# A change to a kernel

A Trainium2 kernel in raw Bass for eight cores. Each change is traced through the code before it is run; then its result is given, and at the end why.

## The inputs

From the reference program:

~~~python
D_MODEL = 1024
BATCH = 8
SEQ = 2048
DEPTH = 1
N_MEM = 256
CONV_DIM = 512
CONV_WIDTH = 31
N_HEADS = 8
N_KV_HEADS = 2
HEAD_DIM = 64
WINDOW = 128
BLOCK = 128
N_MEM_HEADS = 4
MEM_HEAD_DIM = 128
N_BUCKETS = 32
MAX_DISTANCE = 128
N_BRANCHES = 3
D_FF = int(math.ceil(8 * D_MODEL / 3 / 256)) * 256
DEEPNORM_ALPHA = (2 * DEPTH) ** 0.25
DEEPNORM_BETA = (8 * DEPTH) ** -0.25
LN_EPS = 1e-5
NEG_INF = -1e30
ATTN_Q_DIM = N_HEADS * HEAD_DIM
KV_DIM = N_KV_HEADS * HEAD_DIM
MEM_DIM = N_MEM_HEADS * MEM_HEAD_DIM
IN_WIDTHS = (2 * CONV_DIM, ATTN_Q_DIM, KV_DIM, KV_DIM, MEM_DIM, N_BRANCHES * D_MODEL)
IN_DIM = sum(IN_WIDTHS)
kernel_name = "hybrid_conv_window_gqa_memory_encoder"
def setup_inputs(seed: int = 0) -> dict:
    key = jax.random.key(seed)
    ks = jax.random.split(key, 24)
    f32 = jnp.float32
    L = DEPTH
    def nrm(k, shape, scale):
        return jax.random.normal(k, shape, f32) * scale
    beta = DEEPNORM_BETA
    return {
        "x": nrm(ks[0], (BATCH, SEQ, D_MODEL), 1.0),
        "mem": nrm(ks[1], (BATCH, N_MEM, D_MODEL), 1.0),
        "rel_bias": nrm(ks[2], (N_BUCKETS, N_HEADS), 0.5),
        "w_in": nrm(ks[3], (L, D_MODEL, IN_DIM), D_MODEL ** -0.5),
        "b_gate": nrm(ks[4], (L, N_BRANCHES * D_MODEL), 0.1),
        "conv_dw_w": nrm(ks[5], (L, CONV_WIDTH, CONV_DIM), CONV_WIDTH ** -0.5),
        "conv_dw_b": nrm(ks[6], (L, CONV_DIM), 0.02),
        "conv_ln_g": 1.0 + nrm(ks[7], (L, CONV_DIM), 0.02),
        "conv_ln_b": nrm(ks[8], (L, CONV_DIM), 0.02),
        "w_conv_out": nrm(ks[9], (L, CONV_DIM, D_MODEL), beta * CONV_DIM ** -0.5),
        "attn_sink": nrm(ks[10], (L, N_HEADS), 0.5),
        "w_attn_out": nrm(ks[11], (L, ATTN_Q_DIM, D_MODEL), beta * ATTN_Q_DIM ** -0.5),
        "w_mem_kv": nrm(ks[12], (L, D_MODEL, 2 * MEM_DIM), D_MODEL ** -0.5),
        "w_mem_out": nrm(ks[13], (L, MEM_DIM, D_MODEL), beta * MEM_DIM ** -0.5),
        "w_o": nrm(ks[14], (L, D_MODEL, D_MODEL), beta * D_MODEL ** -0.5),
        "ln1_g": 1.0 + nrm(ks[15], (L, D_MODEL), 0.02),
        "ln1_b": nrm(ks[16], (L, D_MODEL), 0.02),
        "w_ffn_in": nrm(ks[17], (L, D_MODEL, 2 * D_FF), D_MODEL ** -0.5),
        "w_ffn_out": nrm(ks[18], (L, D_FF, D_MODEL), beta * D_FF ** -0.5),
        "ln2_g": 1.0 + nrm(ks[19], (L, D_MODEL), 0.02),
        "ln2_b": nrm(ks[20], (L, D_MODEL), 0.02),
    }
~~~

## The kernel

This version passes the check below. Parts that the changes do not touch are left out, as marked.

~~~python
import math
import numpy as np
import concourse.bass as bass
import concourse.mybir as mybir
from concourse.bass_utils import run_bass_kernel_spmd
F32 = mybir.dt.float32
BF16 = mybir.dt.bfloat16
I32 = mybir.dt.int32
ALU = mybir.AluOpType
AF = mybir.ActivationFunctionType
D = 1024
T = 2048
NMEM = 256
IN_DIM = 5376
DFF = 2816
ALPHA = 2.0 ** 0.25
LN_EPS = 1e-5
KB = 1024
UW = T + 48
ORDER = (
    "wawawaawwawaaaawaawawwtamwawamtwwcmwaawuamcwtwcwawcmawcmmamcwawawcautwccamcuaacutwtwawmacmamwuwac"
    "cwcacwamccawwatwctwwacaagwaucwwacccaogmaggggcmoagacawgmccamtamgagcwoumcucwwcatwumcgacaawgcwmcaucc"
# ... lines 23 to 28 stand in the diff
        self.sem, self.n, self.by = nc.alloc_semaphore(name), 0, by
    def count(self, step):
        self.n += self.by
        self[step] = (self.sem, self.n)
        return self[step]
class Queue:
    def __init__(self, eng):
        self.eng, self.reached = eng, {}
    def wait_ge(self, sem, value):
        if self.reached.get(id(sem), 0) < value:
            self.reached[id(sem)] = value
            self.eng.wait_ge(sem, value)
class Plan:
# ... lines 42 to 46 left out
        self.bank, self.room, self.full, self.drained, self.behind = {}, {}, {}, {}, {}
# ... lines 48 to 51 left out
    def add(self, *step):
        self.steps.append(step)
        self.behind[step] = self.tail
        return step
# ... lines 56 to 76 left out
        self.drained[step] = (self.drained_sem[b], self.drained_n[b])
# ... lines 78 to 84 left out
def make_plan(nc):
    p = Plan(nc)
    sig = {}
    def signal(name, by=1):
        sig[name] = Signal(nc, name, by)
# ... lines 90 to 100 left out
    xsum = signal("token_sums")
# ... lines 102 to 113 left out
    have_u, taps_due = set(), []
# ... lines 115 to 126 left out
        at, cached[0] = cached[0], min(22, cached[0] + n)
# ... lines 128 to 168 left out
    def scores(n, kb):
# ... lines 170 to 175 left out
        freed[s] = prob_end.get(r)
# ... lines 177 to 203 left out
    def straight(items):
        for f in items:
# ... lines 206 to 234 left out
    for at, g in ((-12, lambda: xsum_step(0, 0)), (-9, lambda: xsum_step(0, 1)), (-6, lambda: wsum_step(1, 0)),
                  (-3, lambda: xsum_step(0, 2))):
# ... lines 237 to 272 left out
    tiles = [("V", i, "wide") for i in range(5)] + [("gb", i, gb_end[i]) for i in (3, 2, 1, 4)]
# ... lines 274 to 367 left out
        at = p.tail
        unit(3, 0, b, [lambda: wsum_step(3, b + 1, at)] if b < 2 else [])
    p.add("LOADWO")
    for tb in range(2):
        p.add("X", tb)
    w1sum = signal("ffn_weight_sums")
    st = signal("row_squares")
    mean = signal("row_means")
    var = signal("row_variance_terms")
    rs = signal("row_rstd")
    ln1 = signal("ln1_rows")
    x1b = signal("ln1_rows_bf16")
# ... lines 380 to 395 stand in the diff
        unit(3, 1, b, [lambda: fold_w1(b)] if b < 2 else [])
    tail = held.pop()
    uth.count(p.add("TH12", tail))
    gated(("GT12", tail), tail, 0, 1, ("O12", tail), place["P6", tail])
    ends = {"wide": wide_end, "dp2": dp2_end, "gates": p.tail, "merged": gsum["GT12", tail]}
    w1_end[2] = w1_end[3] = ends["gates"]
    p.add("X", 2)
    p.add("LN1T", 1)
    for tb in range(3, 16):
        p.add("X", tb)
        if tb == 5:
            load_w1(2)
    load_w1(3)
# ... lines 409 to 423 left out
    def lines(t, lo, hi):
        if lo <= t - 3 < hi:
            x1b.count(p.add("LNB", t - 3))
        if lo <= t - 4 < hi:
            p.fill(p.add("XT", t - 4))
        if lo <= t < hi:
            st.count(p.add("LNQ", t))
            rows_small(t)
        if lo <= t - 4 < hi:
            s = p.add("XTE", t - 4)
            p.drain(s, p.bank["XT", t - 4])
    def rows(t, lo, hi):
        if lo <= t - 2 < hi:
            scale(t - 2)
        if lo <= t - 1 < hi:
            center(t - 1)
    def chain(t, lo, hi):
        store_rows()
        lines(t, lo, hi)
        rows(t, lo, hi)
    def token_sums(P):
        for i in range(4):
            fsum.count(p.add("FSUM", P, i))
    T_end = {}
    begun = set()
    silu12 = []
    def f1(u, prev, fill=lambda: None, part=None, extra=lambda: None):
        new = u is not None and ("A1", u) not in begun
        if u is not None:
            load_w1(u + 2)
            up, n = u % 2, u % 22 // 2 % 2
            key = ("u",) if up else ("g", n)
        if new:
# ... lines 457 to 459 left out
            freed[s] = T_end.get((key, 0))
        if prev is not None:
# ... lines 462 to 465 left out
            freed[s] = T_end.get("22")
# ... lines 467 to 474 left out
        if prev is not None:
# ... lines 476 to 478 left out
            extra()
            fill()
        if part == "head":
            return
        if u is not None and ("A6", u) not in begun:
# ... lines 484 to 488 left out
            freed[s] = T_end.get((key, 1))
            if not up:
                silu.count(s)
        if prev is not None:
            s = p.add("A4", prev)
# ... lines 494 to 497 left out
            else:
                silu.count(s)
                freed[s] = T_end.get("21")
            fill()
            s = p.add("A3", prev)
            p.fill(s, onto=z)
            w1_end[prev % 4] = p.full[s]
# ... lines 505 to 512 left out
        if u is not None and part is None:
            fold_w1(u + 2)
    for tb in range(16):
        if tb == 15:
            ends["ffn"] = p.tail
            f1(0, None, part="head")
        p.fill(p.add("WO", tb), 2)
        if tb == 15:
            f1(0, None, part="second")
        s = p.add("WOH", tb)
        p.bank[s] = p.bank["WO", tb]
        p.full[s] = p.full["WO", tb]
        p.tail = p.full[s]
        if tb == 13:
            token_sums(0)
        s = p.add("LNH", tb)
        p.drain(s, p.bank["WO", tb], 2)
        if tb == 7:
            fold_w1(2)
# ... lines 532 to 535 left out
    for u in range(22):
        t = 10 + u // 2
        load_w1(u + 2)
        store_rows()
        f1(u, u - 1 if u else None, extra=(lambda: rows(t, 8, 16)) if u % 2 else lambda: None)
# ... lines 541 to 544 left out
    def f2_part(tb, n):
        i = got.get(tb, 0)
# ... lines 547 to 554 left out
    def drain_f1(u, tb):
        f1(None, u, lambda: f2_part(tb, 5))
    ln2r = signal("ln2_rows")
    form = signal("w2_sums")
    asum = signal("ffn_activation_sums")
    vr2 = signal("ln2_variance")
    part2 = signal("ln2_scaled")
    cent = signal("ln2_centered")
    def load_hb(tb):
        p.add("HB", tb)
    def small(tb):
        vr2.count(p.add("L2S", tb))
        rs.count(("L2S", tb))
    def center2(tb):
        cent.count(p.add("L2C", tb))
# ... lines 570 to 577 stand in the diff
            f2_part(tb, at - got.get(tb, 0))
            f()
        f2_part(tb, 44)
# ... lines 581 to 632 stand in the diff
    def square(tb, h):
        st.count(p.add("PQ", tb, h))
    def pair_row(tb, i, parts):
        ln2r.count(p.add("PR", tb, i, parts))
        p.add("OSTP", tb, i, parts)
    def pair_rows(tb, parts=1):
        return ([lambda i=i: cent.count(p.add("PC", tb, i, parts)) for i in range(parts)] +
                [lambda i=i: pair_row(tb, i, parts) for i in range(parts)])
    def f2_pair(tb, todo, counts):
        last = tb == 14
        a, b = tb, tb + 1
        def filler(i):
            for _ in range(counts[i]):
                if todo:
                    todo.pop(0)()
# ... lines 648 to 671 left out
        product("B6", x, keep=True)
# ... lines 673 to 676 left out
        if not last:
# ... lines 678 to 682 left out
            product("B4", x)
        else:
            p3()
            filler(4)
            stats2(a)
            cent.count(p.add("PC", a, 0, 1))
            p7()
            s = p.add("B8", tb)
            p.drain(s, x)
            part2.count(p.add("PA", a))
            ln2r.count(("PA", a))
            p.add("OSTP", a, 0, 1)
            product("B4")
        square(b, 0)
        while todo:
# ... lines 698 to 704 stand in the diff
    f2_pair(14, todo, counts)
    for f in pair_rows(15, 2):
        f()
    return p, sig, place, freed, ends
def build_nc():
    nc = bass.Bass("TRN2", target_bir_lowering=False)
    def din(name, shape):
        return nc.dram_tensor(name, list(shape), F32, kind="ExternalInput").ap()
    x_d = din("x", [T, D])
    xt_d = din("xt", [128, 4, 8, 512])
    memt_d = din("memt", [128, 8, NMEM])
    rbp_d = din("rbp", [32, 8])
    sinkp_d = din("sinkp", [1, 8])
# ... lines 718 to 729 left out
    w_o_d = din("w_o", [128, 8, D])
    w_f1_d = din("w_f1", [22, 128, 4, 4, 128])
    w_f2_d = din("w_f2", [128, 22, D])
    ln1_d = din("ln1", [2, D])
    ln2_d = din("ln2", [2, D])
    out_d = nc.dram_tensor("out", [T, D], F32, kind="ExternalOutput").ap()
# ... lines 736 to 738 left out
    y_d = nc.dram_tensor("y_scratch", [T, D], F32, kind="Internal").ap()
    ARENA = nc.alloc_sbuf_tensor("arena", [128, int(203.75 * KB) // 2], BF16)
    def V(kb, shape, dt=BF16, p0=0):
        esz = 2 if dt == BF16 else 4
        n = 1
        for s in shape[1:]:
            n *= s
        off = int(round(kb * KB))
        a = ARENA[p0:p0 + shape[0], off // 2: off // 2 + (n * esz) // 2]
        if dt != BF16:
            a = a.bitcast(dt)
        if len(shape) >= 3:
            names = "abcdefg"[:len(shape) - 1]
            pat = "p (" + " ".join(names) + ") -> p " + " ".join(names)
            a = a.rearrange(pat, **{nm: shape[i + 1] for i, nm in enumerate(names[:-1])})
        return a
# ... lines 755 to 810 left out
    geb = V(149, [8, 512])
    Brev = V(155.75, [128, 8, 384])
    merged = [V(54, [128, 2, T]), V(116.5, [128, 2, T]), V(124.5, [128, 2, T]), V(132.5, [128, 2, T])]
    wgs = [V(o, [128, 3, 4, 4, 128]) for o in (32, 175.75)]
    wos = [V(48, [128, 3, 4, 256]), V(187.75, [128, 3, 4, 256])]
    gb = [V(44 + 2 * i, [128, 512], F32) for i in range(2)] + [V(62 + 2 * i, [128, 512], F32) for i in range(3)]
    wide = [V(o, [128, 512], F32) for o in (168.5, 170.5, 197.75, 199.75, 201.75)]
    WSLOT = ((0, 1), (3, 2))
    xh = xT.rearrange("p (q i) k t -> p q i k t", q=2)
    SG = [V(140.5, [128, 3, 4, 512]), V(156.5, [128, 3, 4, 512])]
    WS = {(dp, b): V(o, [128, 3, 4, 128]) for dp, at in ((1, (152.5, 172.5, 193.75)), (2, (152.5, 172.5, 193.75)), (3, (48, 172.5, 51)))
          for b, o in enumerate(at)}
    w_o_sb = V(140.5, [128, 8, D])
# ... lines 824 to 830 stand in the diff
    T1 = {0: V(11, [128, 5, 512]), 5: V(66, [128, 2, 512]), 7: V(168.5, [128, 4, 512])}
    T2 = V(156.5, [128, 11, 512])
    T4 = V(174.5, [128, 11, 512])
    SP = [V(32 + 8.25 * i, [128, 3, 11, 128]) for i in range(2)]
    J0, J1 = V(116.5, [128, 20, 1024]), V(54, [128, 2, 1024])
    SA = V(156.5, [128, 3, 4, 512])
    x1b = [V(62 + 2 * i, [128, D]) for i in range(3)]
    w2 = [V(68 + 2 * j, [128, D]) for j in range(22)]
    actT = [V(116.5 + 2 * j, [128, 1024]) for j in range(20)] + [V(54, [128, 1024]), V(56, [128, 1024])]
    w1s = [V(o, [128, 7, 4, 128]) for o in (32, 39, 46, 186.5)]
    TU = [V(168.5 + 2 * i, [128, 512], F32) for i in range(3)]
    TG = [V(174.5 + 2 * i, [128, 512], F32) for i in range(6)]
    junk = V(201.75, [128, D])
    def tile(at):
        return (wide if at[0] == "V" else gb)[at[1]]
    def halves(P, A):
        return [A[:, P, i, 4 * j:4 * j + 4, :] for i in range(2) for j in range(2)]
    def unit_parts(u):
        n = u % 22 // 2 % 2
# ... lines 850 to 857 stand in the diff
    L, H = slice(0, 512), slice(512, 1024)
    def w2_blocks(lo, hi):
        return [W2[:, 11 * k + lo:11 * k + hi, 512 * n:512 * n + 512] for k in range(2) for n in range(2)]
    p, sig, place, freed, ends = make_plan(nc)
    full, drained, room, bank, behind = p.full, p.drained, p.room, p.bank, p.behind
    landed = {}
    def lands(sem, *keys, n=1):
        for key in keys:
            landed_n[id(sem)] = landed_n.get(id(sem), 0) + 16 * n
            landed[key] = (sem, landed_n[id(sem)])
    landed_n = {}
    bias_in, small_in = nc.alloc_semaphore("bias_in"), nc.alloc_semaphore("small_in")
    lands(bias_in, "bias", n=2)
    lands(small_in, "small", n=5)
    block_in = [nc.alloc_semaphore(f"block_in{i}") for i in range(16)]
    row_in = [nc.alloc_semaphore(f"row_in{i}") for i in range(16)]
    for i in range(8):
        lands(block_in[i], ("glu", i // 2, i % 2))
        lands(block_in[8 + i], ("xt", i // 2, i % 2))
    for i in range(16):
        lands(row_in[i], ("u", i // 4, i % 4), ("x", i), ("y", i))
    for name in ("wq", "wkv", "wqm", "memt", "wmk0", "wmk1", "bias_out", "bias_rev", "wo", "ln1t0", "ln1t1", "ln2t0", "ln2t1"):
        lands(nc.alloc_semaphore(name + "_in"), name)
    taps_in = [nc.alloc_semaphore(f"taps_in{i}") for i in range(3)]
    for i in range(16):
        lands(taps_in[i % 3], ("taps", i), n=4)
    wg_in = [[nc.alloc_semaphore(f"wg_in{r}{b}") for b in range(3)] for r in range(2)]
    wout_in = [nc.alloc_semaphore(f"wout_in{r}") for r in range(2)]
    for dp in range(4):
        for b in range(3):
            lands(wg_in[dp % 2][b], ("wg", dp, b), n=1 if dp else 4)
        lands(wout_in[dp % 2], ("wout", dp), n=1 if dp else 3)
    cache_in = nc.alloc_semaphore("w1_cached")
    lands(cache_in, "w1_cached", n=sum(s[0] == "CACHE" for s in p.steps))
    w1_in = [nc.alloc_semaphore(f"w1_in{i}") for i in range(4)]
    for u in range(44):
        lands(w1_in[u % 4], ("w1", u))
    w2_in = [nc.alloc_semaphore(f"w2_in{i}") for i in range(11)]
    for i in range(11):
        lands(w2_in[i], ("w2", i), n=2)
    hb_in = [nc.alloc_semaphore(f"hb_in{i}") for i in range(8)]
# ... lines 899 to 905 stand in the diff
    for name in ("ident_f", "eps", "msk", "ones", "pads", "vones", "vm_ones"):
        consts.count(name)
    tables = Signal(nc, "tables")
    for name in ("ident", "ident4", "bgate", "cvec", "geb", "taps", "expB"):
        tables.count(name)
    sinks = Signal(nc, "sinks")
    sinks.count("esink")
    dve_step = nc.alloc_semaphore("dve_step")
    act_step = nc.alloc_semaphore("act_step")
    pool_step = nc.alloc_semaphore("pool_step")
    def tensor_program():
        pe = Queue(nc.tensor)
# ... lines 918 to 948 left out
        for s in p.steps:
# ... lines 950 to 1104 left out
            elif kind in ("P1", "P2", "P3", "P4", "P5", "P6", "P7"):
# ... lines 1106 to 1109 left out
                xs = sig["token_sums"]
# ... lines 1111 to 1157 left out
            elif kind in ("A1", "A2", "A3", "A4", "A5", "A6", "A7"):
                u = at[0]
                P, W = u // 22, w1s[u % 4]
# ... lines 1161 to 1163 left out
                if kind == "A1":
                    pe.wait_ge(*landed["w1", u])
                    for tb in range(8 * P, 8 * P + 8):
# ... lines 1167 to 1170 left out
                elif kind == "A6":
                    pe.wait_ge(*sig["ffn_weight_sums"]["W1SUM", u])
                    pe.wait_ge(*fs["FSUM", P, 1])
                    product(s, lambda j: W[:, 6, j, :], lambda j: SA[:, 1, j, :], 4, False)
                elif kind == "A5":
                    pe.wait_ge(*fs["FSUM", P, 0])
                    product(s, lambda j: W[:, 4, j, :], lambda j: SA[:, 0, j, :], 4, True)
                elif kind == "A7":
                    pe.wait_ge(*fs["FSUM", P, 2])
                    product(s, lambda j: W[:, 5, j, :], lambda j: S3[:, j, :], 4, False)
                elif kind == "A4":
                    product(s, lambda j: W[:, 1, j, :], lambda j: A22[:, j, :], 4, False)
                else:
                    pe.wait_ge(*fs["FSUM", P, 3])
                    product(s, lambda j: W[:, 2, j, :], lambda j: SA[:, 2, j, :], 4, False)
            elif kind == "F2":
                tb, lo, hi = at
                b = bank["F2", tb]
                c0, hh = (tb % 8) * 128, tb % 8 // 4
                if tb % 8:
                    order = [(half, j) for half in range(2) for j in range(22)]
                else:
                    order = [(half, j) for js in (range(20), range(20, 22)) for half in range(2) for j in js]
                for half, j in order[lo:hi]:
                    if j == 0:
                        for sem, n in room["F2", tb]:
                            pe.wait_ge(sem, n)
                    pe.wait_ge(*landed["w2", j // 2])
                    acts_ready(pe, tb // 8, j, hh)
                    ins = mm(ps[:, b + half, :], actT[j][:, c0:c0 + 128], w2[j][:, half * 512:(half + 1) * 512], j == 0, j == 21)
                if hi == 44:
                    ins.then_inc(full["F2", tb][0], 1)
# ... lines 1203 to 1223 stand in the diff
                elif kind == "B7":
                    pe.wait_ge(*sums["ASUM", tb, 3])
                    product(s, lambda j: actT[j][:, c], lambda j: T3[:, j], 11, False)
                elif kind == "B3":
# ... lines 1228 to 1234 stand in the diff
        done = sig["ffn_activations"]
        if j % 2 == 0:
            q.wait_ge(*(drained["A4", up] if half else done["A2", up]))
        else:
            q.wait_ge(*(done[("A3", up), 22] if half else done["A3", up]))
    def scalar_program():
        act = Queue(nc.scalar)
        steps_n = [0]
        def step(ins):
            steps_n[0] += 1
            ins.then_inc(act_step, 1)
            return act_step, steps_n[0]
        def evacuate(s, dst, src):
# ... lines 1248 to 1250 left out
        def free(s):
            if freed[s] == "wide":
                act.wait_ge(*ends["wide"])
# ... lines 1254 to 1257 left out
        act.wait_ge(*landed["small"])
        nc.scalar.activation(esink8[:], esink8[:], AF.Exp).then_inc(sinks.sem, 1)
        junk_last = None
        for s in p.steps:
# ... lines 1262 to 1351 left out
            elif kind == "SILUT":
                act.wait_ge(*ends["gates"])
                act.wait_ge(*consts["eps"])
                nc.scalar.activation(dnt[:, 0, 0:1], eps_t[:, 0:1], AF.Silu)
            elif kind == "LNQ":
                tb = at[0]
                act.wait_ge(*drained["LNH", tb])
                act.wait_ge(*ends["gates"])
                act.wait_ge(*ends["merged"])
# ... lines 1361 to 1363 left out
            elif kind == "LNS":
                tb = at[0]
                mv, sm = mvt[:, tb % 4, :], hsum[:, 0, tb:tb + 1]
                nc.scalar.activation(mv[:, 0:1], sm, AF.Identity, scale=1.0 / D).then_inc(sig["row_means"].sem, 1)
                nc.scalar.activation(mv[:, 1:2], sm, AF.Square, scale=1.0 / D)
                act.wait_ge(*sig["row_squares"]["LNQ", tb])
                nc.scalar.activation(mv[:, 3:4], stt[:, tb % 4, 1:2], AF.Identity, bias=eps_t[:, 1:2],
                                     scale=1.0 / D).then_inc(sig["row_variance_terms"].sem, 1)
            elif kind == "LNB":
                tb = at[0]
                act.wait_ge(*sig["ln1_rows"]["LNR", tb])
                if tb < 3:
                    act.wait_ge(*ends["merged"])
# ... lines 1377 to 1388 left out
            elif kind in ("A1", "A6", "A7"):
# ... lines 1390 to 1394 left out
                if u < 3:
                    act.wait_ge(*ends["gates"])
                    act.wait_ge(*ends["merged"])
# ... lines 1398 to 1401 left out
            elif kind == "S12":
                buf = unit_parts(at[0])[1]
                act.wait_ge(*drained["A3", at[0]])
                nc.scalar.activation(buf, buf, AF.Silu).then_inc(sig["silu"].sem, 1)
            elif kind == "A4" and at[0] % 2 == 0:
# ... lines 1407 to 1413 left out
            elif kind == "L2Q":
                tb = at[0]
                act.wait_ge(*drained["L2H", tb])
                nc.scalar.activation(junk, HB[tb], AF.Square, accum_out=stt[:, tb % 4, 1:2]).then_inc(sig["row_squares"].sem, 1)
            elif kind == "PQ":
                tb, h = at
                c = H if h else L
                act.wait_ge(*drained[square_after(tb, h)])
                if junk_last:
                    act.wait_ge(*junk_last)
                nc.scalar.activation(junk[:, c], HB[tb][:, c], AF.Square,
                                     accum_out=stt[:, tb % 4, 1 + h:2 + h]).then_inc(sig["row_squares"].sem, 1)
                junk_last = sig["row_squares"][s]
            elif kind == "PA":
                tb = at[0]
                act.wait_ge(*sig["ln2_centered"]["PC", tb, 0, 1])
# ... lines 1430 to 1436 stand in the diff
        dve = Queue(nc.vector)
        steps_n = [0]
        def step(ins):
            steps_n[0] += 1
            ins.then_inc(dve_step, 1)
            return dve_step, steps_n[0]
        def tt(out, a, b, op):
            return nc.vector.tensor_tensor(out=out, in0=a, in1=b, op=op)
        def stt_(out, a, scalar, b, op0, op1, total=None):
            return nc.vector.scalar_tensor_tensor(out=out, in0=a, scalar=scalar, in1=b, op0=op0, op1=op1, accum_out=total)
        def ts(out, a, s1, s2, op0, op1=None):
            if op1 is None:
# ... lines 1449 to 1454 left out
        def fold(raw, sums, last):
            B, S = (a.rearrange("p s k c -> p s (k c)") for a in (raw, sums))
            t = step(tt(S[:, 0:2, :], B[:, 1:3, :], B[:, 0:2, :], ALU.subtract))
            dve.wait_ge(*t)
            t = step(tt(S[:, 2, :], B[:, 2, :], S[:, 0, :], ALU.subtract))
            dve.wait_ge(*t)
            tt(B[:, 1, :], B[:, 3, :], S[:, 2, :], ALU.subtract).then_inc(last, 1)
        def token_sum(A, S, i, last):
            A11, A12, A21, A22 = A
            out, a, b = ((S[:, 0], A21, A22), (S[:, 1], S[:, 0], A11), (A21, A11, A21), (S[:, 2], A12, S[:, 1]))[i]
# ... lines 1465 to 1475 left out
        dve.wait_ge(*landed["small"])
# ... lines 1477 to 1479 left out
        for s in p.steps:
# ... lines 1481 to 1487 left out
            elif kind == "BIAS":
                dve.wait_ge(*drained[s])
                dve.wait_ge(*landed["small"])
# ... lines 1491 to 1634 left out
            elif kind == "XSUM":
# ... lines 1636 to 1638 left out
                else:
                    dve.wait_ge(*sig["token_sums"]["XSUM", Q, 1 if i == 3 else 0])
                token_sum(halves(Q, xh), SG[Q], i, sig["token_sums"].sem)
# ... lines 1642 to 1663 left out
                dve.wait_ge(*full[o])
                if kind == "GT21":
                    dve.wait_ge(*drained["P4", at[0]])
                else:
                    dve.wait_ge(*sig["gate_tanh"]["TH" + kind[2:], at[0]])
                stt_(buf, buf, 1.0, ps[:, bank[o], :], ALU.add, ALU.mult).then_inc(drained[s][0], 1)
            elif kind == "W1SUM":
                u = at[0]
                dve.wait_ge(*landed["w1", u])
                fold(w1s[u % 4][:, 0:4], w1s[u % 4][:, 4:7], sig["ffn_weight_sums"].sem)
            elif kind == "FSUM":
                P, i = at
                if i == 0:
# ... lines 1677 to 1683 stand in the diff
                            dve.wait_ge(*landed["y", tb])
                            dve.wait_ge(*sig["ln1_rows_bf16"]["LNB", tb])
                else:
                    dve.wait_ge(*sig["ln1_token_sums"]["FSUM", P, 1 if i == 3 else 0])
                token_sum(halves(P, x1T), SA, i, sig["ln1_token_sums"].sem)
            elif kind == "LNH":
                tb = at[0]
                dve.wait_ge(*full["WO", tb])
                dve.wait_ge(*landed["x", tb])
                stt_(X1[tb], X1[tb], 2.0 * ALPHA, bank2(bank["WO", tb]), ALU.mult, ALU.add,
                     hsum[:, 0, tb:tb + 1]).then_inc(drained[s][0], 1)
            elif kind == "LNC":
                tb = at[0]
# ... lines 1697 to 1713 left out
                dve.wait_ge(*full[s])
                dve.wait_ge(*drained["A7", u])
                add_bank(unit_parts(u)[2], s)
            elif kind == "A4" and at[0] % 2:
                u = at[0]
                dve.wait_ge(*full[s])
                dve.wait_ge(*drained["A4", u - 1])
                dve.wait_ge(*ends["ffn"])
                tt(actT[u % 22 // 2 * 2][:, 512:1024], ps[:, bank[s], :], unit_parts(u - 1)[3], ALU.mult).then_inc(drained[s][0], 1)
            elif kind == "A3":
                u = at[0]
                dve.wait_ge(*full[s])
# ... lines 1726 to 1761 stand in the diff
                    dve.wait_ge(*done["ASUM", tb, 1 if i < 4 else 2])
                out, x, y = ((S[:, 0, 0:9], J0[:, 0:9, b], J0[:, 11:20, b]), (S[:, 0, 9:11], J0[:, 9:11, b], J1[:, :, b]),
                             (S[:, 1], S[:, 0], J0[:, 0:11, a]), (J0[:, 0:11, b], J0[:, 0:11, a], J0[:, 0:11, b]),
                             (S[:, 2, 0:9], J0[:, 11:20, a], S[:, 1, 0:9]), (S[:, 2, 9:11], J1[:, :, a], S[:, 1, 9:11]))[i]
                tt(out, x, y, ALU.add if i < 2 else ALU.subtract).then_inc(done.sem, 1)
            elif kind == "L2H":
                tb = at[0]
                dve.wait_ge(*full["F2", tb])
                dve.wait_ge(*landed["hb", tb])
                stt_(HB[tb], HB[tb], ALPHA, bank2(bank["F2", tb]), ALU.mult, ALU.add, hsum[:, 1, tb:tb + 1]).then_inc(drained[s][0], 1)
            elif kind == "L2S":
                tb = at[0]
                st, mv = stt[:, tb % 4, :], mvt[:, tb % 4, :]
                dve.wait_ge(*sig["row_squares"]["L2Q", tb])
                t = step(ts(mv[:, 0:1], hsum[:, 1, tb:tb + 1], 1.0 / D, None, ALU.mult))
# ... lines 1777 to 1779 left out
                stt_(mv[:, 1:2], st[:, 1:2], 1.0 / D, mv[:, 1:2], ALU.mult, ALU.subtract).then_inc(sig["ln2_variance"].sem, 1)
            elif kind == "L2C":
# ... lines 1782 to 1785 left out
                stt_(HB[tb], HB[tb], mvt[:, tb % 4, 0:1], ln2t[0], ALU.subtract, ALU.mult).then_inc(sig["ln2_centered"].sem, 1)
            elif kind == "L2R":
# ... lines 1788 to 1790 left out
                stt_(HB[tb], HB[tb], rs16[:, 16 + tb:17 + tb], ln2t[1], ALU.mult, ALU.add).then_inc(sig["ln2_rows"].sem, 1)
            elif kind in ("B1", "B2", "B3", "B4", "B5", "B6", "B7", "B8"):
                tb = at[0]
                a, b = tb, tb + 1
                X, c = HB[a if kind in ("B1", "B2", "B6", "B3") else b], L if kind in ("B1", "B2", "B4", "B8") else H
                first = kind in ("B1", "B5", "B6", "B8") or (kind == "B4" and tb < 14)
                sums = {"B2": hsum[:, 1, a:a + 1], "B3": mvt[:, a % 4, 3:4], "B7": mvt[:, b % 4, 3:4], "B4": hsum[:, 1, b:b + 1]}
                of = ("B7", tb) if kind == "B8" else s
                dve.wait_ge(*full[of])
                if first:
                    dve.wait_ge(*landed["hb", b if kind in ("B5", "B4", "B8") else a])
                else:
                    dve.wait_ge(*drained[{"B2": "B1", "B3": "B6", "B7": "B5", "B4": "B8"}[kind], tb])
                stt_(X[:, c], X[:, c], ALPHA if first else 1.0, ps[:, bank[of], :], ALU.mult, ALU.add,
                     sums.get(kind)).then_inc(drained[s][0], 1)
            elif kind == "PS":
# ... lines 1807 to 1810 left out
                t = step(ts(mv[:, 0:1], hsum[:, 1, tb:tb + 1], mv[:, 3:4], 1.0 / D, ALU.add, ALU.mult))
# ... lines 1812 to 1816 left out
                t5 = step(ts(st[:, 3:4], st[:, 1:2], st[:, 2:3], 1.0 / D, ALU.add, ALU.mult))
# ... lines 1818 to 1820 left out
            elif kind == "PC":
                tb, i, parts = at
                n = D // parts
                c = slice(i * n, i * n + n)
                dve.wait_ge(*var_t["m", tb])
                stt_(HB[tb][:, c], HB[tb][:, c], mvt[:, tb % 4, 0:1], ln2t[0][:, c], ALU.subtract, ALU.mult).then_inc(
                    sig["ln2_centered"].sem, 1)
            elif kind == "PR":
                tb, i, parts = at
                n = D // parts
                c = slice(i * n, i * n + n)
                dve.wait_ge(*sig["row_rstd"]["PS", tb])
                dve.wait_ge(*sig["ln2_centered"]["PC", tb, i, parts])
                stt_(HB[tb][:, c], HB[tb][:, c], rs16[:, 16 + tb:17 + tb], ln2t[1][:, c], ALU.mult, ALU.add).then_inc(
                    sig["ln2_rows"].sem, 1)
# ... lines 1836 to 1845 stand in the diff
        def step(ins):
            steps_n[0] += 1
            ins.then_inc(pool_step, 1)
            return pool_step, steps_n[0]
        def load(key, dst, src):
            nc.gpsimd.dma_start(out=dst, in_=src).then_inc(landed[key][0], 16)
        def load_glu(c, i):
            load(("glu", c, i), wglu[:, c, i], w_glu_d[:, c, i])
        def load_xt(k):
            for h in range(2):
                load(("xt", k, h), xT[:, k, 4 * h:4 * h + 4, :], xt_d[:, k, 4 * h:4 * h + 4, :])
        def power(out, v):
            return nc.gpsimd.tensor_tensor(out=out, in0=v, in1=eps_t[:, 2:3], op=ALU.pow)
# ... lines 1859 to 1886 left out
        for s in p.steps:
# ... lines 1888 to 1918 left out
            elif kind == "CACHE":
                lo, hi = at
                pool.wait_ge(*behind[s])
                load("w1_cached", w1b_d[lo:hi], w_f1_d[lo:hi])
# ... lines 1923 to 1961 left out
            elif kind == "A2" and at[0] % 2:
# ... lines 1963 to 1965 left out
                pool.wait_ge(*ends["ffn"])
                nc.gpsimd.tensor_tensor(out=actT[u % 22 // 2 * 2][:, 0:512], in0=unit_parts(u)[0], in1=unit_parts(u - 1)[0],
                                        op=ALU.mult).then_inc(sig["ffn_activations"].sem, 1)
            elif kind == "A3" and at[0] % 2:
# ... lines 1970 to 1973 left out
                pool.wait_ge(*sig["silu"]["A4", u - 1])
                pool.wait_ge(*ends["ffn"])
                nc.gpsimd.tensor_tensor(out=j[:, 512:1024], in0=up[2], in1=gate[2], op=ALU.mult).then_inc(sig["ffn_activations"].sem, 1)
                pool.wait_ge(*drained[s])
                pool.wait_ge(*sig["silu"]["S12", u - 1])
                nc.gpsimd.tensor_tensor(out=j[:, 0:512], in0=up[1], in1=gate[1], op=ALU.mult).then_inc(sig["ffn_activations"].sem, 1)
            elif kind == "PA":
                tb = at[0]
                pool.wait_ge(*sig["ln2_scaled"][s])
                nc.gpsimd.tensor_tensor(out=HB[tb], in0=HB[tb], in1=ln2t[1], op=ALU.add).then_inc(sig["ln2_rows"].sem, 1)
    def sync_program():
        sp = Queue(nc.sync)
# ... lines 1986 to 1989 left out
        move("small", rv, relvalid_d.partition_broadcast(8).rearrange("p a b -> p (a b)"))
        move("small", bgate[:], bgate_d)
        move("small", dwsc[:], dwsc_d)
        move("small", cvec[:], cvec_d)
        move("small", esink8[:], sinkp_d.partition_broadcast(128).rearrange("p a b -> p (a b)"))
        for s in p.steps:
            kind, *at = s
            if kind == "BIAS":
                sp.wait_ge(*tables["geb"])
                move("bias_out", gexp_d.ap(), geb)
            elif kind == "GLUA":
                k, c = at
                lo = 512 * k + (32 if k else 0)
                hi = 512 * k + (544 if k < 3 else UW - 512 * 3)
                sp.wait_ge(*drained[s])
                sp.wait_ge(*consts["pads"])
                move(("u", k, c), u_d.ap()[:, c, lo:hi], U0[:, c, lo:hi])
            elif kind == "TAPS":
                i = at[0]
                k, c = divmod(i, 4)
                if i > 2:
                    sp.wait_ge(*full["CONV", (i - 3) // 4, (i - 3) % 4])
                sp.wait_ge(*landed["bias_out"])
                sp.wait_ge(*tables["taps"])
                for kk in range(max(k - 1, 0), min(k + 2, 4)):
                    sp.wait_ge(*landed["u", kk, c])
# ... lines 2016 to 2018 left out
            elif kind == "LN1T":
                i = at[0]
                sp.wait_ge(*ends["gates" if i else "dp2"])
                if i:
                    sp.wait_ge(*ends["merged"])
                move(f"ln1t{i}", ln1t[:, i, :], bass.AP(ln1_d.tensor, D * i, [[0, 128], [1, D]]))
            elif kind == "LN2T":
                i = at[0]
                sp.wait_ge(*ends["pass1"])
                sp.wait_ge(*landed["y", 15])
                sp.wait_ge(*sig["ln1_rows_bf16"]["LNB", 15])
                move(f"ln2t{i}", ln2t[i], bass.AP(ln2_d.tensor, D * i, [[0, 128], [1, D]]))
            elif kind == "W1":
                u = at[0]
                if u < 2:
                    sp.wait_ge(*ends["dp2"])
                    if u:
                        sp.wait_ge(*max(v for q, v in sig["gate_sum"].items() if q[0] == "OUT"))
                elif u < 4:
                    sp.wait_ge(*ends["gates"])
# ... lines 2039 to 2044 stand in the diff
                tb = at[0]
                sp.wait_ge(*(behind[s] if tb < 2 else ends["gates"]))
                if tb > 2:
                    sp.wait_ge(*ends["merged"])
                move(("x", tb), X1[tb], x_d[tb * 128:(tb + 1) * 128, :])
            elif kind == "XST":
                tb = at[0]
                sp.wait_ge(*sig["ln1_rows"]["LNR", tb])
                move(("y", tb), y_d[tb * 128:(tb + 1) * 128, :], X1[tb])
            elif kind == "HB":
                tb = at[0]
                sp.wait_ge(*landed["y", tb])
                if tb == 0:
                    sp.wait_ge(*landed["y", 15])
                    sp.wait_ge(*sig["ln1_rows_bf16"]["LNB", 15])
                elif tb == 1:
                    sp.wait_ge(*ends["ffn"])
# ... lines 2062 to 2071 stand in the diff
                sp.wait_ge(*sig["ln2_rows"]["L2R", tb])
                move(s, out_d[tb * 128:(tb + 1) * 128, :], HB[tb])
            elif kind == "OSTP":
                tb, i, parts = at
                n = D // parts
                c = slice(i * n, i * n + n)
                sp.wait_ge(*sig["ln2_rows"][("PA", tb) if tb == 14 else ("PR", tb, i, parts)])
                move(s, out_d[tb * 128:(tb + 1) * 128, c], HB[tb][:, c])
        for sem in out_in:
            sp.wait_ge(sem, landed_n[id(sem)])
    tensor_program()
    scalar_program()
    vector_program()
# ... lines 2085 to 2150 left out
~~~

## The check

Each version is built for the chip and then run in the instruction-level simulator with its race detector on. The run must end, and the outputs must be finite and agree with the reference within bounds. A version can fail by a data race, a semaphore race, a deadlock, NaN or inf, wrong values, a read of memory that it has not written, or a refusal by the build. The simulator fills memory that was never written with NaN and refuses most reads of bytes that still belong to an earlier tile.

## Change 1, to the kernel above

~~~diff
--- before.py
+++ after.py
@@ -23,6 +23,8 @@
     "awkwacatmacaaakwwaawacctcwkwcacmctwacckaawaamwamcwkaummuaccmacktuawaamwacckcaaaawkaacatwbmauwmaam"
     "taauauaaaaaaaa"
 )
+PAIRS = (3, 5, 10, 12, 14)
+HB_HOME = (0, 1, 2, 0, 7, 1, 2, 0, 1, 2, 0, 3, 4, 5, 6, 7)
 class Signal(dict):
     def __init__(self, nc, name, by=1):
         super().__init__()
@@ -380,16 +382,16 @@
     fsum = signal("ln1_token_sums")
     silu = signal("silu")
     act_done = signal("ffn_activations")
-    w1_seen = set(range(2))
+    w1_seen, held_back = set(range(2)), {22}
     w1_end = {}
     def load_w1(u):
-        if u < 44 and u not in w1_seen:
+        if u < 44 and u not in w1_seen and u not in held_back:
             w1_seen.add(u)
             s = p.add("W1", u)
             freed[s] = w1_end.get(u % 4)
     folded = set()
     def fold_w1(u):
-        if u < 44 and u not in folded:
+        if u < 44 and u not in folded and u not in held_back:
             folded.add(u)
             w1sum.count(p.add("W1SUM", u))
     for b in range(3):
@@ -570,8 +572,8 @@
     def scale2(tb):
         ln2r.count(p.add("L2R", tb))
         p.add("OST", tb)
-        if tb < 7:
-            load_hb(tb + 3)
+        if tb < 3:
+            load_hb((3, 5, 6)[tb])
     def f2_block(tb, hooks={}):
         cuts = sorted((44 - at, f) for at, f in hooks.items())
         for at, f in cuts:
@@ -581,52 +583,13 @@
         s = p.add("L2H", tb)
         p.drain(s, p.bank["F2", tb], 2)
         st.count(p.add("L2Q", tb))
-        if tb == 9:
-            return [lambda: small(tb), lambda: center2(tb), lambda: scale2(tb)]
-        small(tb)
-        if tb == 7:
-            return lambda: (center2(tb), scale2(tb))
-        center2(tb)
-        scale2(tb)
-    def w2_sum(name, lo, hi):
-        form.count(p.add(name, lo, hi))
-    drain_f1(21, 0)
-    ends["pass1"] = p.full["A3", 21]
-    load_w1(24)
-    load_w1(25)
-    for i in range(2):
-        p.add("LN2T", i)
-    token_sums(1)
-    for tb in range(3):
-        load_hb(tb)
-    for tb in range(8):
-        rows7 = f2_block(tb, {24: lambda: f1(22, None, part="head"), 8: lambda: f1(22, None, part="second")} if tb == 7 else {})
-        if tb in (1, 2):
-            fold_w1(23 + tb)
-        if 2 <= tb <= 4:
-            w2_sum("T3", 4 * (tb - 2), min(11, 4 * (tb - 1)))
-        if 5 <= tb <= 6:
-            w2_sum("T1", *((0, 5), (5, 7))[tb - 5])
-    for u in range(22, 44):
-        f1(u, u - 1 if u > 22 else None, extra=rows7 if u == 23 else lambda: None)
-        if u == 32:
-            load_hb(10)
-    drain_f1(43, 8)
-    ends["pass2"] = p.full["A3", 43]
-    for tb in range(11, 16):
-        load_hb(tb)
-    w2_sum("T1", 7, 11)
-    w2_sum("T2", 0, 6)
-    w2_sum("T2", 6, 11)
+        return [lambda: small(tb), lambda: center2(tb), lambda: scale2(tb)]
+    def w2_sum(name, lo, hi, P):
+        form.count(p.add(name, lo, hi, P))
     def act_sum(tb, i):
         asum.count(p.add("ASUM", tb, i))
     def act_sums(tb):
         return [lambda i=i: act_sum(tb, i) for i in range(6)]
-    for f in act_sums(10):
-        f()
-    f2_block(8)
-    w2_sum("T4", 0, 6)
-    todo = f2_block(9) + [lambda: w2_sum("T4", 6, 11)]
     def stats2(tb):
         vr2.count(p.add("PS", tb))
         rs.count(("PS", tb))
@@ -698,7 +661,58 @@
             todo.pop(0)()
         stats2(b)
         ends["pair", tb] = p.tail
+    def w2_sums(name, P):
+        cuts = {"T3": (0, 4, 8, 11), "T1": (0, 5, 7, 11), "T2": (0, 6, 11), "T4": (0, 6, 11)}[name]
+        return [lambda lo=lo, hi=hi: w2_sum(name, lo, hi, P) for lo, hi in zip(cuts, cuts[1:])]
+    def do(items):
+        for f in items:
+            f()
     counts = (1, 1, 2, 1, 2, 2)
+    drain_f1(21, 0)
+    ends["pass1"] = p.full["A3", 21]
+    for i in range(2):
+        p.add("LN2T", i)
+    for tb in (0, 1, 2, 4):
+        load_hb(tb)
+    T1, T2, T4, sums3 = w2_sums("T1", 0), w2_sums("T2", 0), w2_sums("T4", 0), act_sums(3)
+    do(w2_sums("T3", 0) + T1[:1])
+    rows0 = f2_block(0)
+    do(T1[1:] + rows0 + T2)
+    rows1 = f2_block(1)
+    do(T4[:1] + rows1 + sums3[:4])
+    rows2 = f2_block(2)
+    do(T4[1:])
+    f2_pair(3, rows2 + sums3[4:] + act_sums(5), (1, 1, 1, 2, 2, 2))
+    todo = pair_rows(3) + [lambda: load_hb(7)] + pair_rows(4)
+    w1_end[2] = p.full["B4", 3]
+    f2_pair(5, todo, counts)
+    held_back.clear()
+    w1_end[0] = w1_end[1] = p.full["B4", 5]
+    load_w1(22)
+    load_w1(24)
+    load_w1(25)
+    for i in range(2):
+        fsum.count(p.add("FSUM", 1, i))
+    fold_w1(22)
+    do(pair_rows(5))
+    load_hb(8)
+    fsum.count(p.add("FSUM", 1, 2))
+    fsum.count(p.add("FSUM", 1, 3))
+    rows7 = f2_block(7, {24: lambda: f1(22, None, part="head"), 8: lambda: (f1(22, None, part="second"), fold_w1(24))})
+    rows7[0]()
+    rows6 = pair_rows(6)
+    late = {23: rows6[:1], 24: rows6[1:] + [lambda: load_hb(9)], 25: rows7[1:2], 26: rows7[2:]}
+    for u in range(22, 44):
+        f1(u, u - 1 if u > 22 else None, extra=lambda: do(late.get(u, [])))
+        if u == 32:
+            load_hb(10)
+    drain_f1(43, 8)
+    ends["pass2"] = p.full["A3", 43]
+    for tb in range(11, 16):
+        load_hb(tb)
+    do(w2_sums("T1", 1)[2:] + w2_sums("T2", 1) + act_sums(10))
+    do(f2_block(8) + w2_sums("T4", 1)[:1])
+    todo = f2_block(9) + w2_sums("T4", 1)[1:]
     for tb in (10, 12):
         f2_pair(tb, todo + act_sums(tb + 2), counts)
         todo = pair_rows(tb) + pair_rows(tb + 1)
@@ -824,7 +838,7 @@
     ln1t = V(193.75, [128, 2, D], F32)
     ln2t = [ln1t[:, i, :] for i in range(2)]
     X1 = [V(o, [128, D], F32) for o in (8, 12, 156.5, 160.5)] + [V(68 + 4 * i, [128, D], F32) for i in range(12)]
-    HB = [V((112, 58, 62)[tb % 3], [128, D], F32) for tb in range(11)] + [V(o, [128, D], F32) for o in (16, 20, 24, 28, 48.5)]
+    HB = [V((112, 58, 62, 16, 20, 24, 28, 48.5)[HB_HOME[tb]], [128, D], F32) for tb in range(16)]
     x1T = V(0, [128, 2, 2, 8, 512])
     W2 = V(68, [128, 22, D])
     T3 = V(0, [128, 11, 512])
@@ -850,8 +864,8 @@
         return TU if u % 2 else [TG[n], TG[2 + n], TG[4], TG[5]]
     def x1_halves(u):
         return halves(u // 22, x1T)
-    def hb_home(tb):
-        return tb % 3 if tb < 11 else tb - 8
+    def rows_out(tb):
+        return ("OSTP", tb, 0, 1) if tb in PAIRS or tb - 1 in PAIRS else ("OST", tb)
     def pair_cols(tb):
         c0 = (tb % 8) * 128
         return slice(c0, c0 + 128), slice(c0 + 128, c0 + 256)
@@ -899,7 +913,7 @@
     out_in = [nc.alloc_semaphore(f"out_in{i}") for i in range(3)]
     for s in p.steps:
         if s[0] == "HB":
-            lands(hb_in[hb_home(s[1])], ("hb", s[1]))
+            lands(hb_in[HB_HOME[s[1]]], ("hb", s[1]))
         if s[0] in ("OST", "OSTP"):
             lands(out_in[s[1] % 3], s)
     consts = Signal(nc, "constants")
@@ -1203,21 +1217,22 @@
             elif kind[0] == "B" and kind[1] in "1234567":
                 tb = at[0]
                 a, c = pair_cols(tb)
-                S = SP[tb // 2 % 2]
+                S, P = SP[1 - PAIRS.index(tb) % 2], tb // 8
                 sums, fm = sig["ffn_activation_sums"], sig["w2_sums"]
                 wait_room(s)
                 if kind == "B1":
-                    for j in range(22):
-                        acts_ready(pe, 1, j, tb % 8 // 4)
+                    for t in (tb, tb + 1):
+                        for j in range(22):
+                            acts_ready(pe, P, j, t % 8 // 4)
                     product(s, lambda j: actT[j][:, a], lambda j: w2[j][:, L], 11, True)
                 elif kind == "B2":
                     product(s, lambda j: actT[11 + j][:, a], lambda j: w2[11 + j][:, L], 11, True)
                 elif kind == "B6":
-                    pe.wait_ge(*fm["T2", 6, 11])
+                    pe.wait_ge(*fm["T2", 6, 11, P])
                     pe.wait_ge(*sums["ASUM", tb, 2])
                     product(s, lambda j: S[:, 1, j], lambda j: T2[:, j], 11, False)
                 elif kind == "B5":
-                    pe.wait_ge(*fm["T1", 7, 11])
+                    pe.wait_ge(*fm["T1", 7, 11, P])
                     pe.wait_ge(*sums["ASUM", tb, 1])
                     T1j = [T1[0][:, j] for j in range(5)] + [T1[5][:, j] for j in range(2)] + [T1[7][:, j] for j in range(4)]
                     product(s, lambda j: S[:, 0, j], lambda j: T1j[j], 11, True)
@@ -1228,7 +1243,7 @@
                     pe.wait_ge(*sums["ASUM", tb, 5])
                     product(s, lambda j: S[:, 2, j], lambda j: w2[11 + j][:, H], 11, False)
                 else:
-                    pe.wait_ge(*fm["T4", 6, 11])
+                    pe.wait_ge(*fm["T4", 6, 11, P])
                     product(s, lambda j: actT[11 + j][:, c], lambda j: T4[:, j], 11, tb == 14)
     def acts_ready(q, P, j, half):
         up = 22 * P + j // 2 * 2 + 1
@@ -1430,7 +1445,7 @@
                 act.wait_ge(*sig["row_rstd"]["PS", tb])
                 nc.scalar.activation(HB[tb], HB[tb], AF.Identity, scale=rs16[:, 16 + tb:17 + tb]).then_inc(sig["ln2_scaled"].sem, 1)
     def square_after(tb, h):
-        if tb % 2 == 0:
+        if tb in PAIRS:
             return ("B3" if h else "B2", tb)
         return ("B7" if h else "B4", tb - 1)
     def vector_program():
@@ -1677,7 +1692,7 @@
                     for tb in range(8 * P, 8 * P + 8):
                         dve.wait_ge(*drained["XTE", tb])
                     if P:
-                        dve.wait_ge(*ends["pass1"])
+                        dve.wait_ge(*full["B6", 5])
                     else:
                         dve.wait_ge(*ends["gates"])
                         for tb in range(4):
@@ -1726,36 +1741,35 @@
                 dve.wait_ge(*drained["A6", u])
                 add_bank(unit_parts(u)[1], s)
             elif kind == "T1":
-                lo, hi = at
+                lo, hi, P = at
                 B11, B12, B21, B22 = w2_blocks(lo, hi)
                 w2_ready(dve)
-                if lo == 7:
-                    pass2_done(dve)
+                pass_done(dve, P)
                 tt(T1[lo], B12, B11, ALU.subtract).then_inc(sig["w2_sums"].sem, 1)
             elif kind == "T3":
-                lo, hi = at
+                lo, hi, P = at
                 B11, B12, B21, B22 = w2_blocks(lo, hi)
                 w2_ready(dve)
                 dve.wait_ge(*ends["pass1"])
                 tt(T3[:, lo:hi, :], B22, B12, ALU.subtract).then_inc(sig["w2_sums"].sem, 1)
             elif kind == "T2":
-                lo, hi = at
+                lo, hi, P = at
                 B11, B12, B21, B22 = w2_blocks(lo, hi)
-                dve.wait_ge(*sig["w2_sums"]["T3", 8, 11])
+                pass_done(dve, P)
+                dve.wait_ge(*sig["w2_sums"]["T3", 8, 11, 0])
                 tt(T2[:, lo:hi, :], T3[:, lo:hi, :], B11, ALU.add).then_inc(sig["w2_sums"].sem, 1)
             elif kind == "T4":
-                lo, hi = at
+                lo, hi, P = at
                 B11, B12, B21, B22 = w2_blocks(lo, hi)
-                dve.wait_ge(*sig["w2_sums"]["T2", 6, 11])
+                dve.wait_ge(*sig["w2_sums"]["T2", 6, 11, P])
                 tt(T4[:, lo:hi, :], B21, T2[:, lo:hi, :], ALU.subtract).then_inc(sig["w2_sums"].sem, 1)
             elif kind == "ASUM":
                 tb, i = at
                 a, b = pair_cols(tb)
-                S = SP[tb // 2 % 2]
+                S = SP[1 - PAIRS.index(tb) % 2]
                 done = sig["ffn_activation_sums"]
                 if i == 0:
-                    if tb < 14:
-                        pass2_done(dve)
+                    pass_done(dve, tb // 8)
                     if tb == 14:
                         dve.wait_ge(*ends["pair", 10])
                 if i > 1:
@@ -1836,10 +1850,11 @@
     def w2_ready(q):
         for i in range(11):
             q.wait_ge(*landed["w2", i])
-    def pass2_done(q):
-        q.wait_ge(*ends["pass2"])
-        q.wait_ge(*sig["ffn_activations"]["A3", 43])
-        q.wait_ge(*drained["A4", 43])
+    def pass_done(q, P):
+        u = 22 * P + 21
+        q.wait_ge(*ends["pass2" if P else "pass1"])
+        q.wait_ge(*sig["ffn_activations"]["A3", u])
+        q.wait_ge(*drained["A4", u])
     def gpsimd_program():
         pool = Queue(nc.gpsimd)
         steps_n = [0]
@@ -2039,6 +2054,8 @@
                     sp.wait_ge(*ends["merged"])
                 else:
                     sp.wait_ge(*freed[s])
+                    if u == 22:
+                        sp.wait_ge(*landed[rows_out(4)])
                 sp.wait_ge(*landed["w1_cached"])
                 move(("w1", u), w1s[u % 4][:, 0:4], w1b_d[u % 22])
             elif kind == "X":
@@ -2062,10 +2079,15 @@
                 elif tb == 2:
                     for i in (13, 14, 15):
                         sp.wait_ge(*full["XT", i])
+                elif tb == 4:
+                    sp.wait_ge(*ends["pass1"])
                 elif tb < 11:
-                    sp.wait_ge(*landed["OST", tb - 3])
+                    sp.wait_ge(*landed[rows_out(max(t for t in range(tb) if HB_HOME[t] == HB_HOME[tb]))])
+                elif tb == 15:
+                    pass_done(sp, 1)
+                    sp.wait_ge(*landed[rows_out(4)])
                 else:
-                    pass2_done(sp)
+                    pass_done(sp, 1)
                 move(("hb", tb), HB[tb], y_d[tb * 128:(tb + 1) * 128, :])
             elif kind == "OST":
                 tb = at[0]
~~~

### Trace

1. The hunks in order.
 - `PAIRS`, `HB_HOME`: pairs 3, 5, 10, 12, 14 and a home index 0..7 for each row block.
 - `held_back = {22}`: W1 load and fold of unit 22 deferred.
 - `scale2`, `f2_block`: reloads 3, 5, 6; row steps returned as a list.
 - New pass-1 schedule: T1..T4 carry P, pairs 3 and 5 added, FSUM 1 moved later.
 - `HB`, `rows_out`, `hb_in`: addresses, keys, semaphores.
 - PE B steps: `S`, P, `acts_ready` over both blocks.
 - `square_after`, FSUM wait, T and ASUM waits, `pass_done`.
 - Sync: W1 22, HB 4, HB below 11, HB 15.

2. Homes. Does a load overwrite rows still leaving? Home 0 holds 0, 3, 7, 10; home 1 holds 1, 5, 8; home 2 holds 2, 6, 9; home 7 holds 4, 15. The `max(...)` gives HB 3→OST 0, 5→OST 1, 6→OST 2, 7→`("OSTP",3,0,1)`, 8→OSTP 5, 9→OSTP 6, 10→OST 7. Each key exists: `pair_rows` has parts=1 and 7 is a single. Each store step precedes its load in the plan, so sync does not wait on its own later DMA: `load_hb(7)` follows `pair_rows(3)`, `load_hb(8)` follows `pair_rows(5)`, and HB 9 follows `rows6`.

3. Can the shared `out_in[tb % 3]` be met by another DMA's increments? The DMA page of the Trainium skill warns of two DMAs in flight on one semaphore. Index 0: OST 0 (16), OSTP 3 (32), OSTP 6 (48). Sync waits 16 at HB 3 before issuing OSTP 3, and 32 at HB 7 before OSTP 6. Index 1: OST 1 waited at HB 5, OSTP 4 issued later, waited at 32 by W1 22, then OST 7, waited at HB 10. Index 2: OST 2 at HB 6, OSTP 5 at HB 8. Every next DMA is issued behind the wait on the same queue. HB 15's wait on OSTP 4 is already reached and is skipped by `Queue`.

4. Home 7 is 48.5..52.5 KiB, inside `w1s[2]` (46..53). Unit 18 was its last pass-1 user; unit 22 is held by both tests. HB 4 waits `ends["pass1"]`, the full of A3 21, which follows unit 18 on PE. W1 22 then waits `full["B4", 3]` and `landed[rows_out(4)]`. HB 15 waits `pass_done(sp, 1)`, after unit 42.

5. `SP` is 3·11·128·2 = 8448 bytes: SP[0] 32..40.25, SP[1] 40.25..48.5. Index rule: pair 3→SP[1], 5→SP[0], 10→SP[1], 12→SP[0], 14→SP[1]. These touch w1s slots 0, 1, 2. ASUM step 0 waits `pass_done(dve, 0)`, so units 20, 21 and 18 are read. Loads 24 and 25 use `w1_end[0] = w1_end[1] = p.full["B4", 5]`, load 22 uses B4 3. Unit 23 sits in slot 3 (186.5..193.5), outside SP and T4 (174.5..185.5). Later, load 26 takes the full of A3 22, because `w1_end` is reset there.

6. Sums over pass-1 memory. T3 (0..11) and T1[0] (11..16) cover the P=0 half of `x1T`; its PE readers end with pass 1, waited. T1[5] (66..68) covers `x1b[2]`, read by XT before A3 21 on PE. T2 (156.5..167.5) covers SA, T1[7] covers TU, T4 covers TG. Could pass-1 readers on Pool or DVE still hold TU and TG? `pass_done` waits `["A3", 21]`, Pool's second increment, and `drained["A4", 21]`. T4 sits behind T2 on the DVE queue, so it inherits these.

7. Pass 2 takes the memory back. FSUM 1 writes SA over T2; its wait is now `full["B6", 5]`, the last reader of T2 on PE. DVE's own T4 read of T2 is signalled to B4 3, which precedes B6 5 on PE. ACT fills TG and TU only on fulls of A steps issued after B4 5; the PSUM page says matmuls complete in program order. T1[7:11], T2 and T4 are rebuilt with P=1; T3, T1[0] and T1[5] lie where no pass-2 buffer writes. The rebuilt T2 waits T3 (8, 11, 0), a key that exists.

8. `actT` in place: ASUM overwrites only the second block's columns. Pair 3 has columns 384..512 and 512..640, crossing the half; B1 loops `t in (tb, tb + 1)` over `acts_ready` with t%8//4 = 0 and 1. Pair 5 has 640..896, block 7 has 896..1024. No F2 single reads an overwritten column. Pass-2 writes follow unit 23's PE steps, after F2 7.

9. Statistics. `mvt` and `stt` rows go by tb%4: pair 3 uses 3 and 0, pair 5 uses 1 and 2, block 7 uses 3, block 8 uses 0. L2S 0 precedes pair 3 on DVE, and PR 3 and PR 4 precede blocks 7 and 8. Does ACT's `junk` lose an order? L2Q 7 follows PQ 6; `stats2(6)` on DVE precedes L2H 7, and L2Q waits on L2H. The lines showing PS waiting for PQ are left out. For PQ 3 after L2Q 2, `small(2)` is the first item of the filler, in the place small(9) has for pair 10.

10. Deadlock by DVE order: pair 3 carries ASUM 4 and 5 in its todo. Items are small, center, scale, ASUM 3/4, ASUM 3/5, then ASUM 5. With (1, 1, 1, 2, …) both come out at filler 3. In the printed last branch `filler(4)` follows `p3()`; the earlier filler calls are in left-out lines, so nothing printed puts a consumer ahead of filler 3. ASUM 5 all flushes by the `while todo` before pair 5. The DVE wait on W2 in T3 comes earlier than before, but F2 0 needs the same loads.

11. Extras: `extra()` runs only when `prev` is set, and the `late` keys start at 23, so none is lost. OST 7 (u=26) precedes HB 10 (u=32). W1SUM 22 waits on W1 22, which waits on OSTP 4, flushed in pair 5.

12. No printed line yields a fault. The riskiest new access is W1 22 over SP[1] and HB 4, closed by `full["B4", 3]` and `sp.wait_ge(*landed[rows_out(4)])`. The residue is the unseen filler order in pair 3, where a deadlock would be the form. The forecast is a pass.

Verdict before the run: it passes the check (chance of passing: 80 in 100).

### Result

The version passed the check. It also gave the right result on a Trainium2 chip.

## Why change 1 passed

A near version failed with a data race:

~~~text
RaceCondition: Single-core race (core 0)
WRITE(arena) without proper synchronization with prior op READ(arena) which is PE instruction #4479, but this WRITE is only synchronized with PE instructions through #4466. The current op is SDMA packets on HWDGE queue of SP (qSPDynamicHW) engines 0,1,2,3,4,5,6,7,8,9,10,11,12,13,14,15 (#160 on engine 0).
Prior Instruction I-5436 :  PE Matmult out=[dt.float32@ps_set+2560:[[4096, 128], [1, 512]]] in=[dt.bfloat16@arena_set+47616:[[104320, 128], [1, 512]], dt.bfloat16@arena_set+23552:[[104320, 128], [1, 128]]] start_tensor_calc=False stop_tensor_calc=False tile_size=(128, 128) tile_position=(0, 0) 
[cut]
~~~

From that version to this one:

~~~diff
--- before.py
+++ after.py
@@ -675,11 +675,13 @@
     for tb in (0, 1, 2, 4):
         load_hb(tb)
-    T1, T2 = w2_sums("T1", 0), w2_sums("T2", 0)
-    do(w2_sums("T3", 0))
-    do(T1[:1] + f2_block(0) + T1[1:])
-    do(T2[:1] + f2_block(1) + act_sums(3)[:1])
-    todo = T2[1:] + act_sums(3)[1:3] + f2_block(2) + act_sums(3)[3:] + w2_sums("T4", 0) + act_sums(5)
-    do(todo[:3])
-    f2_pair(3, todo[3:], counts)
+    T1, T2, T4, sums3 = w2_sums("T1", 0), w2_sums("T2", 0), w2_sums("T4", 0), act_sums(3)
+    do(w2_sums("T3", 0) + T1[:1])
+    rows0 = f2_block(0)
+    do(T1[1:] + rows0 + T2)
+    rows1 = f2_block(1)
+    do(T4[:1] + rows1 + sums3[:4])
+    rows2 = f2_block(2)
+    do(T4[1:])
+    f2_pair(3, rows2 + sums3[4:] + act_sums(5), (1, 1, 1, 2, 2, 2))
     todo = pair_rows(3) + [lambda: load_hb(7)] + pair_rows(4)
     w1_end[2] = p.full["B4", 3]
@@ -697,7 +699,8 @@
     fsum.count(p.add("FSUM", 1, 2))
     fsum.count(p.add("FSUM", 1, 3))
-    rows7 = f2_block(7, {24: lambda: f1(22, None, part="head"), 8: lambda: f1(22, None, part="second")})
+    rows7 = f2_block(7, {24: lambda: f1(22, None, part="head"), 8: lambda: (f1(22, None, part="second"), fold_w1(24))})
     rows7[0]()
-    late = {23: pair_rows(6) + [lambda: load_hb(9)], 24: rows7[1:]}
+    rows6 = pair_rows(6)
+    late = {23: rows6[:1], 24: rows6[1:] + [lambda: load_hb(9)], 25: rows7[1:2], 26: rows7[2:]}
     for u in range(22, 44):
         f1(u, u - 1 if u > 22 else None, extra=lambda: do(late.get(u, [])))
@@ -1215,5 +1218,5 @@
                 tb = at[0]
                 a, c = pair_cols(tb)
-                S, P = SP[PAIRS.index(tb) % 2], tb // 8
+                S, P = SP[1 - PAIRS.index(tb) % 2], tb // 8
                 sums, fm = sig["ffn_activation_sums"], sig["w2_sums"]
                 wait_room(s)
@@ -1764,5 +1767,5 @@
                 tb, i = at
                 a, b = pair_cols(tb)
-                S = SP[PAIRS.index(tb) % 2]
+                S = SP[1 - PAIRS.index(tb) % 2]
                 done = sig["ffn_activation_sums"]
                 if i == 0:
~~~

The easiest place to break is `w1s[2]`, 46 to 53 KiB, which overlaps `SP[1]`, 40.25 to 48.5 KiB. The load of unit 22 into it waits on `w1_end[2] = p.full["B4", 3]` and on `landed[rows_out(4)]`, the stored rows of block 4, whose last steps run among those of pair 5. Both waits cover pair 3; neither is there to cover all of pair 5. `S = SP[1 - PAIRS.index(tb) % 2]` keeps that right: pair 3, index 0, takes `SP[1]`, while pair 5 takes `SP[0]`, whose slots 0 and 1 are reloaded only after `p.full["B4", 5]`.

The near version had `SP[PAIRS.index(tb) % 2]`, so pair 5 used `SP[1]`. The message's stationary operand starts at element 23552, which is byte 47104, 46 KiB: `S[:, 2, 1]` of `SP[1]`. Its moving operand at element 47616 is 93 KiB, `w2[12][:, H]`. Together they are the second product of a B3. The j = 0 operand at 45.75 KiB ends where the slot begins, so j = 1 is the first that overlaps. The message does not name the pair, but in that version only pairs 5 and 12 used `SP[1]`, and every load into `w1s[2]` comes before pair 12. Load 26 waits for A3 of unit 22, which follows pair 5 on PE, so the race is B3 of pair 5 against the `("W1", 22)` DMA. The order that the DMA did have ended 13 PE instructions short of the read, at #4466 against #4479. The rest of the diff moves sums and row steps and leaves the waits of that DMA as they were.

The deciding rule comes from the code: a slot's reload must wait for the last PE reader of those bytes. The skill's SBUF page says DMA uses ports separate from the engines; what orders the two here is the semaphore wait.

The trace in hindsight. Steps 5 and 12 decided it: the index rule put pair 3 in `SP[1]`, and `full["B4", 3]` closes the reload of unit 22 there. Steps 9 and 10 rested on left-out lines, the PS wait for PQ and the filler order in pair 3; step 5 also needed the `SP` readers of pairs 3 and 5 to come before B4 on PE, an order that the left-out lines of `f2_pair` fix. The pass settles all three for this program's order: no deadlock and no race there. The trace's recounted figures hold: 8448 bytes for one SP buffer, 16, 32 and 48 on `out_in`.

To carry over. When a ping-pong buffer overlaps slots that a DMA refills, check for each slot that the semaphore gating its refill belongs to the user which that parity really puts there; flipping the index alone can break it.
